# A change to a kernel

A Trainium2 kernel in raw Bass. Each change is traced through the code before it is run; then its result is given, and at the end why.

## The inputs

From the reference program:

~~~python
D_MODEL = 1024
BATCH = 1
SEQ = 256
DEPTH = 1
M_HEADS = 4
M_HEAD_DIM = D_MODEL // (2 * M_HEADS)
M_CHUNK = 64
CONV_W = 4
A_HEADS = 8
A_KV_GROUPS = 2
A_HPG = A_HEADS // A_KV_GROUPS
A_HEAD_DIM = D_MODEL // (2 * A_HEADS)
CMP_BLOCK = 32
CMP_STRIDE = 16
SEL_BLOCK = 64
SEL_TOP_N = 16
WINDOW = 512
Q_BLOCK = 128
FORCED_BONUS = 1e3
NUM_BUCKETS = 32
MAX_DISTANCE = 128
N_EXPERTS = 32
TOP_K = 4
D_EXPERT = D_MODEL
SWIGLU_LIMIT = 7.0
SWIGLU_ALPHA = 1.702
EXPERT_ROWS = 128
EPS = 1e-6
D_MIX = M_HEADS * M_HEAD_DIM + A_HEADS * A_HEAD_DIM
SPLIT_SIZES = (
    M_HEADS * M_HEAD_DIM,
    M_HEADS * M_HEAD_DIM,
    M_HEADS * M_HEAD_DIM,
    M_HEADS * M_HEAD_DIM,
    M_HEADS,
    M_HEADS,
    A_HEADS * A_HEAD_DIM,
    A_KV_GROUPS * A_HEAD_DIM,
    A_KV_GROUPS * A_HEAD_DIM,
    A_KV_GROUPS * A_HEAD_DIM,
    A_KV_GROUPS * A_HEAD_DIM,
    A_KV_GROUPS * A_HEAD_DIM,
    A_KV_GROUPS * A_HEAD_DIM,
    A_HEADS * 3,
)
D_IN = sum(SPLIT_SIZES)
IDX_DIM = 64
def setup_inputs(seed=0):
    out = dict(first_inputs(seed))
    for name, value in second_inputs(seed + 1).items():
        if name != "x":
            out[name + "_2"] = value
    return out
def setup_inputs(seed=0):
    import zlib
    import numpy as np
    out = dict(_drawn_inputs(seed))
    spreads = {}
    factors = {'g_post_ffn': 4.075,
     'pos_cmp_k': 200.0,
     'b_router': 4.311,
     'b_up': 8.0,
     'b_down': 8.0,
     'ada_b_2': 8.0,
     'q_norm_g_2': 8.0,
     'k_norm_g_2': 8.0,
     'idx_k_ln_g_2': 83.279,
     'idx_k_ln_b_2': 200.0,
     'conv_b_2': 8.0,
     'd_skip_2': 5.772,
     'ssm_norm_g_2': 3.676,
     'a_log_2': 29.384}
    for name, (base, spread) in spreads.items():
        noise = np.random.default_rng([zlib.crc32(name.encode()), seed]).standard_normal(out[name].shape)
        drawn = base * np.exp(spread * noise) if base else spread * noise
        out[name] = jnp.asarray(drawn.astype(out[name].dtype))
    for name, factor in factors.items():
        out[name] = (out[name] * factor).astype(out[name].dtype)
    return out
~~~

## The kernel

This version passes the check below. Parts that the changes do not touch are left out, as marked.

~~~python
import itertools
import math
from contextlib import ExitStack, nullcontext
import numpy as np
import concourse.bass as bass
from concourse import mybir
F32 = mybir.dt.float32
F32R = mybir.dt.float32r
BF16 = mybir.dt.bfloat16
I32 = mybir.dt.int32
ALU = mybir.AluOpType
ACT = mybir.ActivationFunctionType
AX = mybir.AxisListType
P = 128
SEQ = 256
TT = SEQ // P
D = 1024
# ... lines 18 to 21 left out
AH, AD = 8, 64
CMP_BLOCK, CMP_STRIDE = 32, 16
NCMP = (SEQ - CMP_BLOCK) // CMP_STRIDE + 1
NBUCKET, MAXDIST = 32, 128
NE, TOPK = 32, 4
# ... lines 27 to 33 left out
SH, SP, SG, SN = 32, 64, 4, 128
# ... lines 35 to 45 left out
C_ID, C_ONES, C_TRI, C_TRIS, C_ZERO, C_CM, C_CMT, C_IOTA = (i * P for i in range(8))
# ... lines 47 to 53 left out
C_W = C_SUM4 + 32
# ... lines 55 to 69 left out
    for at, rot in ((C_FREQ, ROT), (C_FREQ + ROT // 2, IROT)):
# ... lines 71 to 91 left out
    for name, (at, n) in rows.items():
# ... lines 93 to 140 left out
class Steps:
# ... lines 142 to 145 left out
    def link(self, eng, ins):
        self.n += 1
        ins.then_inc(self.order, 1)
        eng.wait_ge(self.order, self.n)
    def done(self, eng, ins, sem):
        n = self.counts.get(sem.name, 0) + 1
        self.counts[sem.name] = n
        ins.then_inc(sem, 1)
        eng.wait_ge(sem, n)
def two_layers(nc, A, cst_in, c32_in, out):
    with ExitStack() as ctx:
        sems = {}
        def sb(name, shape, dt=F32, at=ctx):
            return at.enter_context(nc.sbuf_tensor(name, shape, dt))
        def sm(name):
            if name not in sems:
                sems[name] = nc.alloc_semaphore(name)
            return sems[name]
# ... lines 164 to 166 left out
        ps = ctx.enter_context(nc.psum_tensor("ps", [P, 8, 512], F32))
        cst = sb("cst", [P, C_W])
# ... lines 169 to 172 left out
        rstd = sb("rstd", [P, SEQ])
# ... lines 174 to 179 left out
        idn = cst[:, C_ID:C_ID + P]
        ones = cst[:, C_ONES:C_ONES + P]
# ... lines 182 to 189 left out
        ROWS, TOTAL = 96, SEQ * TOPK
        y_dram = nc.dram_tensor("y_dram", (TOTAL + ROWS, D), F32).ap()
        V = Steps(sm("dve_order"))
# ... lines 193 to 200 left out
        def load_slab(sp, n, spec, stream=""):
# ... lines 202 to 231 left out
        def columns_by_tokens(pe, n, bank, src=None, first=True, last=True):
# ... lines 233 to 239 left out
        def half_slab(pe, n, j2, bank, src, come=None):
# ... lines 241 to 269 left out
        def norm_squares(act, src, sq, tiles, after=None):
# ... lines 271 to 274 left out
        def norm_sums(pe, sq, bank, signal, ready, first, per=1):
# ... lines 276 to 347 left out
        with nc.Block() as block:
            @block.sync
            def _(sp):
                sp.dma_start(xtok, A["x"].rearrange("(t p) d -> p t d", p=P)).then_inc(sm("x_in"), 16)
# ... lines 352 to 354 left out
            def _(pool):
                n = N_OF["in", "kv"]
                pool.wait_ge(sm(f"slab_ready{n % len(slots)}"), slab_count(SLABS1, n))
                pool.dma_start(bgate[:], bass.AP(A["b_gates"].tensor, 0, [[0, P], [1, 8]])).then_inc(sm("small_in"), 16)
                for par in range(2):
                    at = slice(64 * par, 64 * par + 64)
                    every = bass.ds(par, CMP_BLOCK // 2, step=2)
                    for dst, name in ((wck, "w_cmp_k"), (wcv, "w_cmp_v")):
                        pool.dma_start(dst[at, :, :], A[name][every].rearrange("l d e -> d l e")).then_inc(sm("small_in"), 16)
                pool.wait_ge(sm("cst_in"), 16)
                pool.dma_start(y_dram[0:TOTAL, :].rearrange("(p a) d -> p a d", p=P),
                               cst[:, 0:D].unsqueeze(1).to_broadcast([P, TOTAL // P, D])).then_inc(sm("rows_filled"), 16)
                pool.dma_start(wr[:], A["w_router"].rearrange("(k p) e -> p k e", p=P)).then_inc(sm("router_in"), 16)
                pool.dma_start(br[:], A["b_router"]).then_inc(sm("router_in"), 16)
# ... lines 369 to 372 left out
            def _(act):
                act.dma_start(cst[:], cst_in).then_inc(sm("cst_in"), 16)
                for rows, where in ((rows1, R1), (rows2, R2), (rows3, R3)):
                    for vec, (at, n) in where.items():
                        act.dma_start(rows[at:at + n, :], A[vec]).then_inc(sm("rows_in"), 16)
                for kind, name in enumerate(("pos_cmp_k", "pos_cmp_v")):
                    for par in range(2):
                        at = 72 + CMP_BLOCK // 2 * kind
                        act.dma_start(rows2[at:at + CMP_BLOCK // 2, 64 * par:64 * par + 64],
                                      A[name][bass.ds(par, CMP_BLOCK // 2, step=2)]).then_inc(sm("rows_in"), 16)
                act.dma_start(relb[:], A["rel_bias"]).then_inc(sm("c32_in"), 16)
# ... lines 384 to 429 left out
                def exps(u):
                    b, t = UNITS[u]
                    act.wait_ge(sm("logits_ready"), u + 1)
                    L = L1 if t else L0
                    for sl in range(AH):
                        ins = act.activation(L[:, sl, :], L[:, sl, :], ACT.Exp, bias=nmax[:, b, t, sl:sl + 1],
# ... lines 436 to 469 left out
                for h in range(MH):
                    act.activation(LM1[:, h, :], LM1[:, h, :], ACT.Exp, bias=nM[:, 1, h:h + 1])
                    ins = act.activation(LM0[:, h, :], LM0[:, h, :], ACT.Exp, bias=nM[:, 0, h:h + 1])
# ... lines 473 to 507 left out
            def _(pe):
# ... lines 509 to 544 left out
                def turn(u, first, last):
                    for r in range(first, last):
                        dst = ps[:, TURN_BANK[u][r], :]
                        for i in range(4):
# ... lines 549 to 551 left out
                            else:
                                b, t, s, q = ROUNDS[u][r]
                                L = L1 if t else L0
# ... lines 555 to 708 left out
            def _(dve):
                f = gt[:, :, MH:8]
                def logits(u):
# ... lines 712 to 716 left out
                    L = L1 if t else L0
# ... lines 718 to 721 left out
                def probs(u):
                    b, t = UNITS[u]
                    L = L1 if t else L0
# ... lines 725 to 732 left out
                def conv(m, h):
                    dve.wait_ge(sm("in_taken"), 7 + 2 * m + h)
                    for j in (2 * h, 2 * h + 1):
                        dst = qkT[:, 4 * m + j, :]
                        V.link(dve, dve.tensor_scalar(dst, zc[:, j, 0:SEQ], col("conv_qk", 4 * m + j), None, ALU.mult))
                        for tap in range(1, 4):
                            ins = dve.scalar_tensor_tensor(dst, zc[:, j, tap:tap + SEQ], col("conv_qk", 8 * tap + 4 * m + j),
# ... lines 740 to 742 left out
                            else:
                                V.link(dve, ins)
# ... lines 745 to 761 left out
                for k in range(KT):
                    dve.scalar_tensor_tensor(hT[:, k, :], xT[:, k, :], gain[:, k:k + 1], rstd[:], ALU.mult, ALU.mult)\
# ... lines 764 to 767 left out
                for swapped in range(2):
                    if swapped:
                        dve.wait_ge(sm("kvx_in"), 64)
                    for kind in range(2):
                        for par in range(2):
                            half = slice(64 * par, 64 * par + 64)
# ... lines 774 to 789 left out
                for g in range(2):
                    V.link(dve, dve.tensor_copy(kcm[:, g, :], ps[:, 7, g * NCMP:(g + 1) * NCMP]))
                    ins = dve.tensor_copy(vcm[:, g, :], ps[0:NCMP, 7, AD * (g + 1):AD * (g + 2)])
                    (V.done(dve, ins, sm("kcm_ready")) if g else V.link(dve, ins))
# ... lines 794 to 801 left out
                V.link(dve, dve.tensor_tensor(LM1, spread, cst[:, C_ZERO:C_ZERO + SEQ].unsqueeze(1)
                                              .to_broadcast([P, MH, SEQ]), ALU.add))
                V.done(dve, dve.tensor_tensor(LM0, spread[:, :, 0:P], cst[:, C_CM:C_CM + P].unsqueeze(1)
# ... lines 805 to 815 left out
                for par in range(2):
                    heads = slice(4 * par, 4 * par + 4)
# ... lines 818 to 820 left out
                    ins = dve.scalar_tensor_tensor(Lc[:, 1, heads, :], sc[:, 1], AD ** -0.5,
                                                   TB[:, heads, bass.ds(31, NCMP, step=16)], ALU.mult, ALU.add)
                    (V.done(dve, ins, sm("c_copied")) if par else V.link(dve, ins))
# ... lines 824 to 829 left out
                for t in range(TT):
                    ok = cst[:, C_VALC + t * NCMP:C_VALC + (t + 1) * NCMP].unsqueeze(1).to_broadcast([P, AH, NCMP])
# ... lines 832 to 837 left out
                    ins = dve.tensor_tensor(Lc[:, t], Lc[:, t], esum[:, 2, t, :].unsqueeze(2)
                                            .to_broadcast([P, AH, NCMP]), ALU.mult)
                    (V.done(dve, ins, sm("pc_ready")) if t == TT - 1 else V.link(dve, ins))
# ... lines 841 to 868 left out
        PER = -(-SEQ // ROWS)
        UPS, DOWNS = 8, 4
        EXPERT_SEMS = ("b3_in router_in h2_turned h2t_ready routed sel_ready counted count_ready places_summed "
                       "gate_ready gate_turned gt_ready b_part b_rest h2l_ready router_logits router_exp hot_ready "
# ... lines 873 to 879 stand in the diff
        gT = wr[0:NE].rearrange("p k e -> p (k e)")
        moe = ctx.enter_context(ExitStack())
        raw_more = sb("raw_more", [P, 2, 2 * D], at=moe)
        raw = [half for slot in slots for half in (slot[:, 0:4].rearrange("p k n -> p (k n)"), slot[:, 4:8].rearrange("p k n -> p (k n)"))] \
# ... lines 884 to 895 stand in the diff
        def load_down(sp, e, d, sem):
            src = A["w_down"][bass.ds(e, 1), 2 * d * P:2 * (d + 1) * P, :].rearrange("a (f p) n -> p (a f) n", p=P)
            sp.dma_start(raw[UPS + d].rearrange("p (f n) -> p f n", f=2), src).then_inc(sem, 16)
        with ExitStack() as pe_:
            h2h = sb("h2h", [P, TT, D], F32R, at=pe_)
            h2l = sb("h2l", [P, TT, D], F32R, at=pe_)
            hot = sb("hot", [P, TT, TOTAL], F32R, at=pe_)
            row_id = sb("row_id", [P, TOTAL], at=pe_)
            gate = sb("gate", [P, TT, NE], at=pe_)
# ... lines 905 to 908 left out
            sel = sb("sel", [P, TT, NE], at=pe_)
            place = sb("place", [P, TT, NE], at=pe_)
            place4 = sb("place4", [P, TT, 8], at=pe_)
            mine = row_id[:, 0:TT * TOPK * NE].rearrange("p (t j e) -> p t j e", t=TT, j=TOPK)
# ... lines 913 to 919 left out
            last_slab = {n % len(slots): n for n in range(len(SLABS1))}
            two = lambda a, i: a[:, 2 * i:2 * i + 2, :].rearrange("p k t -> p (k t)")
            with nc.Block() as block:
                @block.sync
# ... lines 924 to 930 stand in the diff
                        load_down(sp, 0, d, sm(f"raw_in{UPS + d}"))
                    for n, slot in sorted((n, slot) for slot, n in last_slab.items()):
                        sp.wait_ge(sm("slab_used"), n + 1)
                        for j in (2 * slot, 2 * slot + 1):
# ... lines 935 to 943 left out
                def _(pe):
# ... lines 945 to 968 left out
                    def turn(t):
                        for k in range(KT):
                            mm = pe.transpose(ps[:, 2 * t + k // 4, (k % 4) * P:(k % 4 + 1) * P],
                                              hT[:, k, t * P:(t + 1) * P], idn)
# ... lines 973 to 976 left out
                    for t in range(TT):
                        dst = ps[:, 4, SEQ + t * NE:SEQ + (t + 1) * NE]
                        pe.matmul(dst, parts[:, t * P:(t + 1) * P], cst[:, C_SEL3:C_SEL3 + NE], start=True, stop=False)
                        mm = pe.matmul(dst, cst[0:1, C_ONES:C_ONES + P], br[:], start=False, stop=True)
# ... lines 981 to 984 left out
                    for t in range(TT):
                        mm = pe.matmul(ps[0:NE, 6, SEQ:SEQ + 1], sel[:, t, :], cst[:, C_ONES:C_ONES + 1],
                                       start=(t == 0), stop=(t == TT - 1))
                    mm.then_inc(sm("counted"), 1)
                    tris = cst[:, C_TRIS:C_TRIS + P]
                    here = [ps[:, 5, t * NE:(t + 1) * NE] for t in range(TT)]
                    pe.matmul(here[0], tris, sel[:, 0, :], start=True, stop=False)
                    pe.wait_ge(sm("count_ready"), 1)
                    before = cnt.to_broadcast([NE, P])
                    pe.matmul(here[0], before, cst[0:NE, C_TRIS:C_TRIS + NE], start=False, stop=True)
                    pe.matmul(here[1], tris, sel[:, 1, :], start=True, stop=False)
# ... lines 996 to 1004 stand in the diff
                            ks = range(4 * group, 4 * group + 4)
                            for t in range(TT):
                                pe.wait_ge(sm("h2l_ready"), TT)
                                pe.wait_ge(sm("hot_ready"), 2 * h + t + 1)
# ... lines 1009 to 1019 left out
                    for t in range(TT):
                        mm = pe.transpose(ps[0:NE, 6, t * P:(t + 1) * P], gate[:, t, :], idn)
# ... lines 1022 to 1024 left out
                    pe.matmul(ps[:, 4, 0:24], mrows[:], cst[0:96, C_SUM4:C_SUM4 + 24], start=True, stop=True)\
                        .then_inc(sm("mod_turned"), 1)
                @block.scalar
                def _(act):
                    S.done(act, act.activation(rstd[:, 0:1], cst[:, C_ONES:C_ONES + 1], ACT.Sqrt), sm("root_there"))
# ... lines 1030 to 1061 left out
                    for n in range(2 * KT):
                        act.wait_ge(sm("rows_picked"), n + 1)
                        h, k = divmod(n, KT)
                        if n in (9, 15):
                            at = slice(0, 2 * NE if n == 9 else NE)
# ... lines 1067 to 1069 left out
                               sm("rows_copied"))
                @block.vector
                def _(dve):
                    V.done(dve, dve.tensor_tensor(gain[:], mod[:, 16:24], colv("g_post_mix"), ALU.mult), sm("gain_ready"))
# ... lines 1074 to 1080 stand in the diff
                    norm_rstd(dve, 4, (sm("x_summed"), 2))
                    both = rstd[:].unsqueeze(1).to_broadcast([P, 2, SEQ])
                    for i in range(KT // 2):
                        pair = slice(2 * i, 2 * i + 2)
# ... lines 1085 to 1089 left out
                    for k in range(KT):
                        dve.scalar_tensor_tensor(hT[:, k, :], xT[:, k, :], gain[:, k:k + 1], rstd[:], ALU.mult, ALU.mult)\
# ... lines 1092 to 1096 left out
                    for t in range(TT):
                        V.link(dve, dve.max(top[:, t, :], lg[:, t, 0:NE]))
                        V.link(dve, dve.memset(top[:, t, TOPK:], -2e38))
                        V.link(dve, dve.match_replace(rep[:, t, :], top[:, t, :], lg[:, t, :], -3e38))
                    V.done(dve, dve.tensor_single_scalar(sel[:], rep[:, :, 0:NE], -3e38, ALU.is_equal), sm("sel_ready"))
# ... lines 1102 to 1110 left out
                    V.link(dve, dve.scalar_tensor_tensor(place[:], ps[:, 5, 0:TT * NE].rearrange("p (t e) -> p t e", t=TT), 1.0,
                                                         sel[:], ALU.add, ALU.mult))
                    for t in range(TT):
                        V.link(dve, dve.max(place4[:, t, :], place[:, t, :]))
                    V.link(dve, dve.tensor_scalar(place4[:], place4[:], 1.0, None, ALU.subtract))
                    for h in range(2):
                        at = slice(512 * h, 512 * h + 512)
                        for t in range(TT):
                            V.link(dve, dve.tensor_scalar(hot[:, t, at], row_id[:, at], place4[:, t, 0:1], None, ALU.is_equal))
                            for j in range(1, TOPK):
                                ins = dve.scalar_tensor_tensor(hot[:, t, at], row_id[:, at], place4[:, t, j:j + 1],
                                                               hot[:, t, at].bitcast(F32), ALU.is_equal, ALU.add)
                                (V.done(dve, ins, sm("hot_ready")) if j == TOPK - 1 else V.link(dve, ins))
# ... lines 1124 to 1128 left out
                    V.link(dve, dve.tensor_tensor(rep[:, :, 0:NE], rep[:, :, 0:NE], sel[:], ALU.mult))
                    V.link(dve, dve.tensor_reduce(gsum, rep[:, :, 0:NE], AX.X, ALU.add))
                    V.link(dve, dve.reciprocal(gsum, gsum))
                    V.done(dve, dve.tensor_tensor(gate[:], rep[:, :, 0:NE], gsum.unsqueeze(2)
                                                  .to_broadcast([P, TT, NE]), ALU.mult), sm("gate_ready"))
# ... lines 1134 to 1143 stand in the diff
                        for j in range(TOPK):
                            V.link(dve, dve.scalar_tensor_tensor(mine[:, t, j, :], place[:, t, :], place4[:, t, j:j + 1],
# ... lines 1146 to 1151 stand in the diff
                    dve.wait_ge(sm("mod_turned"), 3)
                    V.link(dve, dve.tensor_tensor(mod2[:], ps[:, 4, 0:24], colv("ada_b_2"), ALU.add))
        xg = sb("xg", [P, KT, ROWS], at=moe)
        one3 = sb("one3", [3 * NE, 32], BF16, at=moe)
        gl = sb("gl", [P, 3, 256], at=moe)
        li = sb("li", [P, 3, 256], at=moe)
        sg = sb("sg", [P, 3, 256], at=moe)
        aT = sb("aT", [P, KT, ROWS], at=moe)
        ye = sb("ye", [P, 3, 256], at=moe)
        got = sb("got", [P, TT, 3, D], at=moe)
# ... lines 1162 to 1167 stand in the diff
        PLACES = (3, 2, 1, 0)
        BUFFER = {3: 0, 2: 1, 1: 2, 0: 0}
        def flagged(eng):
            return eng.If(eng.value_load(flag[0:1, 0:1], min_val=0, max_val=1))
        with nc.Block() as block:
            s = lambda tag, name: sm(tag + name)
            @block.sync
            def _(sp):
# ... lines 1176 to 1189 left out
                with flagged(sp):
                    sp.wait_ge(s("", "down_used"), NE * DOWNS)
                    with sp.Fori(0, NE) as e:
                        for r in range(PER):
                            n = e * PER + r
                            for k in range(UPS):
                                load_up(sp, e, k, s("more_", f"raw_in{k}"))
                            sp.wait_ge(s("more_", "up_used"), n * UPS + UPS)
                            for d in range(DOWNS):
                                load_down(sp, e, d, s("more_", f"raw_in{UPS + d}"))
                    sp.wait_ge(s("more_", "down_used"), NE * PER * DOWNS)
# ... lines 1201 to 1204 left out
            def _(pool):
                def fetch(tag, j):
                    for t in range(TT):
                        pool.indirect_dma_start(got[:, t, BUFFER[j], :], None, y_dram[0:TOTAL, :],
# ... lines 1209 to 1215 stand in the diff
                with flagged(pool):
                    pool.wait_ge(s("", "added"), TT * TOPK)
                    pool.wait_ge(s("more_", "ye_stored"), 32 * NE * PER)
                    for j in PLACES:
                        if j == 0:
                            pool.wait_ge(s("more_", "added"), TT)
                        fetch("more_", j)
            @block.tensor
            def _(pe):
# ... lines 1225 to 1240 left out
                def turn(tag, n):
                    pe.wait_ge(s(tag, "act_ready"), n + 1)
                    for u in range(3):
                        for c in range(2):
                            b = 2 * u + c
                            mm = pe.transpose(ps[:, 3 + b // 4, (b % 4) * P:(b % 4 + 1) * P], gl[:, u, c * P:(c + 1) * P], idn)
                    mm.then_inc(s(tag, "act_turned"), 1)
                def down(tag, n):
                    pe.wait_ge(s(tag, "aT_ready"), n * 2 + 2)
                    pe.wait_ge(s(tag, "ye_copied"), n + 1)
                    for f in range(KT):
                        if f % 2 == 0:
                            pe.wait_ge(s(tag, f"raw_in{UPS + f // 2}"), n * 16 + 16)
                        w = raw[UPS + f // 2][:, (f % 2) * D:(f % 2 + 1) * D]
                        for u in range(3):
                            for q, _, block_of, part in TILES[u]:
                                mm = pe.matmul(ps[32 * q:32 * q + 32, 5 + u, 0:256], aT[:, f, 32 * block_of:32 * block_of + 32],
# ... lines 1258 to 1269 stand in the diff
                    pe.wait_ge(s("", "lin_ready"), i + 1)
# ... lines 1271 to 1288 stand in the diff
                        mm = pe.matmul(sums[:, k, t * P:(t + 1) * P], acc[:, t, k * P:(k + 1) * P], diag[:, t, :],
                                       start=True, stop=True)
                    if k % 2 == 1:
                        mm.then_inc(sm("sum_turned"), 1)
                norm_sums(pe, sq, 0, "x_summed", "sq_ready", KT)
            @block.scalar
            def _(act):
                def start_of(e, r):
                    return act.value_load(first_row[0:1, bass.ds(e + r * (NE + 1), 1)], min_val=0, max_val=TOTAL)
                def rows(tag, e, r):
                    act.activation(one3[:], sel3[:, bass.ds(e, 1)].to_broadcast([3 * NE, 32]), ACT.Copy)\
                        .then_inc(s(tag, "xg_ready"), 1)
                    act.activation(xg[:], xsel[:, :, bass.ds(start_of(e, r), ROWS)], ACT.Copy).then_inc(s(tag, "xg_ready"), 1)
                def sigmoid(tag, n):
                    act.wait_ge(s(tag, "glu_ready"), n + 1)
                    act.activation(sg[:], gl[:], ACT.Sigmoid, scale=ALPHA).then_inc(s(tag, "sig_ready"), 1)
                def turned(tag, n):
                    act.wait_ge(s(tag, "act_turned"), n + 1)
                    flat = bank2(3)[:, 0:6 * P].rearrange("p (b t) -> p b t", b=6)
                    act.activation(aT[:, 0:6, :], flat[:, :, 0:ROWS], ACT.Copy).then_inc(s(tag, "aT_ready"), 1)
                    act.activation(aT[:, 6:8, :].rearrange("p c (u t) -> p u c t", u=3),
                                   flat[:, :, ROWS:].rearrange("p (u c) t -> p u c t", u=3), ACT.Copy)\
                        .then_inc(s(tag, "aT_ready"), 1)
                def store(tag, e, r, n):
                    row = start_of(e, r)
                    act.wait_ge(s(tag, "ye_copied"), n + 2)
                    act.dma_start(y_dram[bass.ds(row, ROWS), 0:768], ye[0:ROWS].rearrange("p u n -> p (u n)"))\
                        .then_inc(s(tag, "ye_stored"), 16)
                    act.dma_start(y_dram[bass.ds(row, ROWS), 768:D].rearrange("(u p) n -> p u n", u=3), ye[ROWS:P])\
                        .then_inc(s(tag, "ye_stored"), 16)
                rows("", 0, 0)
                sigmoid("", 0)
                rows("", 1, 0)
                with act.Fori(0, NE - 1) as i:
                    turned("", i)
                    sigmoid("", i + 1)
# ... lines 1325 to 1331 stand in the diff
                        for r in range(PER):
                            n = e * PER + r
                            sigmoid("more_", n)
                            turned("more_", n)
                            rows("more_", e + (r + 1) // PER, (r + 1) % PER)
# ... lines 1337 to 1343 stand in the diff
                S.done(act, act.activation(ssq[:], ssq[:], ACT.Sqrt), sm("ssq_root"))
                norm_squares(act, xT, sq, range(KT), ("x2_ready", 0))
                norm_root(act, 4)
                for k in range(KT):
# ... lines 1348 to 1351 left out
            def _(dve):
                def swiglu(tag, n):
                    dve.wait_ge(s(tag, "up_used"), n * UPS + UPS)
                    dve.tensor_scalar(gl[:], ps[:, 0:3, 0:256], LIMIT, None, ALU.min).then_inc(s(tag, "glu_ready"), 1)
                    dve.tensor_scalar(li[:], ps[:, 0:3, 256:512], LIMIT, -LIMIT, ALU.min, ALU.max).then_inc(s(tag, "lin_ready"), 1)
                    dve.wait_ge(s(tag, "glu_ready"), n + 1)
                    dve.wait_ge(s(tag, "lin_ready"), n + 1)
                    dve.scalar_tensor_tensor(li[:], li[:], 1.0, gl[:], ALU.add, ALU.mult).then_inc(s(tag, "act_linked"), 1)
                    dve.wait_ge(s(tag, "act_linked"), n + 1)
                    dve.wait_ge(s(tag, "sig_ready"), n + 1)
                    dve.tensor_tensor(gl[:], li[:], sg[:], ALU.mult).then_inc(s(tag, "act_ready"), 1)
                def copy_y(tag, n):
                    dve.wait_ge(s(tag, "down_used"), n * DOWNS + DOWNS)
                    dve.tensor_copy(ye[:], ps[:, 5:8, 0:256]).then_inc(s(tag, "ye_copied"), 1)
# ... lines 1366 to 1384 stand in the diff
                copy_y("", 0)
                with dve.Fori(1, NE - 1) as i:
                    swiglu("", i + 1)
                    dve.wait_ge(s("", "ye_stored"), i * 32)
# ... lines 1389 to 1401 stand in the diff
                            n = e * PER + r
                            swiglu("more_", n)
                            copy_y("more_", n)
                            dve.wait_ge(s("more_", "ye_stored"), n * 32 + 32)
                            dve.memset(li[:], 0.0).then_inc(s("more_", "ye_emptied"), 1)
                            dve.wait_ge(s("more_", "ye_emptied"), n + 1)
                    add("more_", 3)
                    add("more_", 2)
                    add("more_", 1)
                    add_bias("more_")
                    add("more_", 0)
                V.link(dve, dve.tensor_tensor(gain[:], mod[:, 40:48], colv("g_post_ffn"), ALU.mult))
                dve.wait_ge(sm("ssq_ready"), TT)
                V.done(dve, dve.tensor_scalar(ssq[:], ssq[:], 1.0 / D, EPS, ALU.mult, ALU.add), sm("ssq_mean"))
                dve.wait_ge(sm("ssq_root"), 1)
                V.link(dve, dve.reciprocal(ssq[:], ssq[:]))
                for t in range(TT):
                    V.done(dve, dve.tensor_scalar(diag[:, t, :], idn, ssq[:, t:t + 1], None, ALU.mult), sm("diag_ready"))
# ... lines 1420 to 1425 left out
                for k in range(KT):
                    dve.scalar_tensor_tensor(hT[:, k, :], xT[:, k, :], gain[:, k:k + 1], rstd[:], ALU.mult, ALU.mult)\
                        .then_inc(sm("h_scaled"), 1)
        moe.close()
        retire(" ".join(n for n in list(sems) if n in EXPERT_SEMS or n.startswith("more_")))
# ... lines 1431 to 1471 left out
        def unit_by_columns(pe, u, bank, src, srcs, groups=(range(KT),), come=None):
# ... lines 1473 to 1491 left out
        pos = sb("pos", [P, TT], I32, at=att2)
        posf = sb("posf", [P, TT], at=att2)
        if True:
            with nc.Block() as block:
# ... lines 1496 to 1500 left out
                def _(act):
                    for name, (at, w) in BC.items():
                        act.dma_start(bc[:, at:at + w], bass.AP(A[name].tensor, 0, [[0, P], [1, w]]))\
                            .then_inc(sm("bc_in"), 16)
                    with nc.allow_non_contiguous_dma("256 positions"):
                        act.dma_start(pos[:], A["positions_2"].rearrange("(t p) a -> p (t a)", p=P)).then_inc(sm("pos_in"), 16)
# ... lines 1507 to 1515 left out
                def _(pe):
                    for u in range(U_ZA):
                        n, c = divmod(u, 2)
# ... lines 1519 to 1550 left out
        with ExitStack() as pi:
# ... lines 1552 to 1588 left out
            with nc.Block() as block:
# ... lines 1590 to 1594 left out
                def _(pool):
                    G.done(pool, pool.memset(taps[:], 0.0), sm("taps_zero"))
                    for i in range(HALVES - ZHALVES):
                        pool.wait_ge(sm("half_taken"), ZHALVES + i + 1)
                        c = xbc[:, 2 * i:2 * i + 2, :]
                        for tap in range(3):
                            ins = pool.tensor_tensor(c, c, taps[:, i % 2, tap], ALU.add)
# ... lines 1602 to 1606 left out
                def _(act):
                    taken = [0]
                    def silu(i):
                        act.wait_ge(sm("b_conv_ready"), i + 1)
                        for j in range(2):
                            k = 2 * i + j
                            ins = act.activation(xbc[:, k, :], xbc[:, k, :], ACT.Silu, bias=col("conv_b_2", k))
                        S.done(act, ins, sm("b_silu_ready"))
                    def take(count):
                        for _ in range(count):
# ... lines 1617 to 1623 left out
                            else:
# ... lines 1625 to 1629 left out
                                for j in range(2):
                                    for tap in range(4):
                                        late = 3 - tap
                                        dst = taps[:, i % 2, tap, j, late:] if late else xbc[:, 2 * i + j, :]
                                        ins = act.activation(dst, src[:, j, 0:SEQ - late], ACT.Copy,
# ... lines 1635 to 1655 left out
                    def exps(t):
                        act.wait_ge(sm("b_logits"), t + 1)
                        L = A1 if t else A0
                        for h in range(QH):
                            ins = act.activation(L[:, h, :], L[:, h, :], ACT.Exp, bias=nm2[:, t, h:h + 1],
# ... lines 1661 to 1679 left out
                def _(pe):
# ... lines 1681 to 1702 left out
                    def turn(t, s_):
                        L = A1 if t else A0
# ... lines 1705 to 1750 left out
                def _(dve):
# ... lines 1752 to 1792 left out
                    for t in range(TT):
# ... lines 1794 to 1796 left out
                        for h in range(IH):
                            src = ps[:, 6 + h % 2, (h // 2) * w:(h // 2) * w + w]
                            dst = s_ if h == 0 else tmp[:, 0:w]
                            ins = dve.tensor_scalar(dst, src, 0.0, wix[:, t, h:h + 1], ALU.max, ALU.mult)
# ... lines 1801 to 1815 left out
                        L = A1 if t else A0
# ... lines 1817 to 1821 left out
                    for t in range(TT):
                        L = A1 if t else A0
# ... lines 1824 to 1840 left out
        with ExitStack() as pj:
# ... lines 1842 to 1866 left out
            with nc.Block() as block:
# ... lines 1868 to 1989 left out
                def _(dve):
# ... lines 1991 to 2012 left out
                    for t in range(TT):
                        yv = y[:, t, :].rearrange("p (h q) -> p h q", h=SH)
                        ins = dve.tensor_tensor(yv, xs[:, t, :].rearrange("p (h q) -> p h q", h=SH),
# ... lines 2016 to 2081 left out
        with ExitStack() as pk:
# ... lines 2083 to 2086 left out
            with nc.Block() as block:
# ... lines 2088 to 2131 left out
                def _(act):
                    for i in range(8):
                        act.wait_ge(sm("y_turned"), i + 1)
                        for j in range(2):
                            kk = 2 * i + j
                            ins = act.activation(yh[:, kk, :], ps[:, i % 4, j * SEQ:(j + 1) * SEQ], ACT.Copy,
# ... lines 2138 to 2215 left out
~~~

## The check

Each version is built for the chip and then run in the instruction-level simulator with its race detector on. The run must end, and the outputs must be finite and agree with the reference within bounds. A version can fail by a data race, a semaphore race, a deadlock, NaN or inf, wrong values, a read of memory that it has not written, or a refusal by the build. The simulator fills memory that was never written with NaN and refuses most reads of bytes that still belong to an earlier tile.

## Change 1, to the kernel above

~~~diff
--- before.py
+++ after.py
@@ -873,7 +873,7 @@
                        "rows_picked rows_copied root_there ysq_ready ysum_ready y_scaled gain_ready x1sq_ready x1_ready "
                        "parts_made parts_copied totals_summed "
                        "xg_ready up_used down_used glu_ready lin_ready act_linked sig_ready act_ready act_turned aT_ready "
-                       "ye_emptied ye_copied ye_stored bdn_in added bias_summed bias_added "
+                       "hot31_ready hot31_turned ye_emptied ye_copied ye_stored bdn_in added bias_summed bias_added "
                        "ssq_ready ssq_mean ssq_root diag_ready sum_turned").split() \
             + [f"raw_in{j}" for j in range(UPS + DOWNS)] \
             + [f"got{j}{t}" for j in range(TOPK) for t in range(TT)]
@@ -884,12 +884,14 @@
             + [raw_more[:, j, :] for j in range(2)]
         dest = sb("dest", [P, TT, TOPK], I32, at=moe)
         gate4 = sb("gate4", [P, TT, TOPK], at=moe)
-        bdn = sb("bdn", [NE, D], at=moe)
+        low_high = sb("low_high", [P, D], at=moe)
+        bdn = low_high[0:NE, :]
+        last_row, last_gate, gate0 = [rstd[:, TT * i:TT * i + TT] for i in range(3)]
         xsel = sb("xsel", [P, KT, TOTAL + ROWS], at=moe)
         bup = sb("bup", [3 * NE, 2 * DE], BF16, at=moe)
         sel3 = sb("sel3", [3 * NE, NE + 1], BF16, at=moe)
         flag = sb("flag", [1, 1], I32, at=moe)
-        first_row = sb("first_row", [1, PER * (NE + 1)], I32, at=moe)
+        first_row = rstd[0:1, 32:32 + PER * (NE + 1)].bitcast(I32)
         def load_up(sp, e, k, sem):
             src = A["w_up"][bass.ds(e, 1), k * P:(k + 1) * P, :].rearrange("a p n -> p (a n)")
             sp.dma_start(raw[k], src).then_inc(sem, 16)
@@ -924,7 +926,7 @@
                 def _(sp):
                     for n in range(N_OF["in", "o"] + 1 + SLOTS, len(SLABS1)):
                         load_slab(sp, n, SLABS1[n])
-                    sp.dma_start(bdn[:], A["b_down"]).then_inc(sm("bdn_in"), 16)
+                    sp.dma_start(bdn, A["b_down"]).then_inc(sm("bdn_in"), 16)
                     for part in range(3):
                         sp.dma_start(b3[NE * part:NE * part + NE, :], A["b_up"]).then_inc(sm("b3_in"), 16)
                     for d in (2, 3):
@@ -996,9 +998,8 @@
                     pe.matmul(here[1], ones, sel[:, 0, :], start=False, stop=False)
                     pe.matmul(here[1], before, cst[0:NE, C_TRIS:C_TRIS + NE], start=False, stop=True)\
                         .then_inc(sm("places_summed"), 1)
-                    pe.matmul(ps[0:1, 7, 0:NE], cst[:, C_ONES:C_ONES + 1], sel[:, 0, :], start=True, stop=False)
-                    pe.matmul(ps[0:1, 7, 0:NE], cst[:, C_ONES:C_ONES + 1], sel[:, 1, :], start=False, stop=True)\
-                        .then_inc(sm("totals_summed"), 1)
+                    pe.matmul(ps[:, 7, 0:NE], ones, sel[:, 0, :], start=True, stop=False)
+                    pe.matmul(ps[:, 7, 0:NE], ones, sel[:, 1, :], start=False, stop=True).then_inc(sm("totals_summed"), 1)
                     mod(17, 4)
                     for h in range(2):
                         for group in range(2):
@@ -1074,7 +1075,6 @@
                     V.link(dve, dve.memset(sel3[:, NE:], 0.0))
                     V.link(dve, dve.tensor_copy(sel3[:, 0:NE], cst[0:3 * NE, C_SEL3:C_SEL3 + NE]))
                     V.link(dve, dve.memset(lg[:, :, NE:], -2e38))
-                    V.link(dve, dve.memset(first_row[:], 0))
                     for i in range(TOTAL // P):
                         V.link(dve, dve.tensor_scalar(row_id[:, i * P:(i + 1) * P], cst[:, C_IOTA:C_IOTA + P], float(i * P),
                                                       None, ALU.add))
@@ -1134,10 +1134,14 @@
                     dve.wait_ge(sm("totals_summed"), 1)
                     V.link(dve, dve.tensor_reduce(fl, ps[0:1, 7, 0:NE], AX.X, ALU.max))
                     V.link(dve, dve.tensor_single_scalar(flag[:], fl, float(ROWS), ALU.is_gt))
+                    V.link(dve, dve.memset(first_row, 0))
                     for r in range(PER):
                         V.link(dve, dve.tensor_scalar(first_row[:, r * (NE + 1):r * (NE + 1) + NE], ps[0:1, 5, 0:NE],
                                                       float(r * ROWS), float(TOTAL), ALU.add, ALU.min))
                     V.link(dve, dve.memset(xsel[:, :, TOTAL:], 0.0))
+                    V.link(dve, dve.tensor_scalar(last_row, place[:, :, NE - 1], ps[:, 7, NE - 1:NE], float(-TOTAL - 1),
+                                                  ALU.add, ALU.add))
+                    V.link(dve, dve.tensor_copy(last_gate, gate[:, :, NE - 1]))
                     V.link(dve, dve.tensor_copy(dest[:], place4[:, :, 0:TOPK]))
                     V.link(dve, dve.tensor_scalar(place4[:], place4[:], 1.0, None, ALU.add))
                     for t in range(TT):
@@ -1146,6 +1150,7 @@
                                                                  gate[:, t, :], ALU.is_equal, ALU.mult))
                     V.link(dve, dve.tensor_reduce(gate4[:].rearrange("p t j -> p (t j)"),
                                                   mine.rearrange("p t j e -> p (t j) e"), AX.X, ALU.add))
+                    V.link(dve, dve.scalar_tensor_tensor(gate0, last_row, 0.0, gate4[:, :, 0], ALU.is_lt, ALU.mult))
                     rest(2, NE)
                     dve.wait_ge(sm("gate_turned"), 1)
                     V.link(dve, dve.tensor_copy(gT[:], ps[0:NE, 6, 0:SEQ]))
@@ -1162,6 +1167,8 @@
         ssq = sb("ssq", [P, TT], at=moe)
         acc = hT[:].rearrange("p k t -> p (k t)").rearrange("p (t d) -> p t d", t=TT)
         diag = gl[:, 0, :].rearrange("p (t n) -> p t n", t=TT)
+        picks = sb("picks", [ROWS, TT * P], at=moe)
+        picks3 = low_high[ROWS:P, 0:3 * TT * P].rearrange("p (u n) -> p u n", u=3)
         sq = xsel[:].rearrange("p k r -> p (k r)")[:, 0:KT * SEQ].rearrange("p (k t) -> p k t", k=KT)
         sums = ps[:, 4:8, :].rearrange("p b (h t) -> p (b h) t", h=2)
         TILES = [[(q, u, q, u) for q in range(3)] + [(3, u, u, 3)] for u in range(3)]
@@ -1209,7 +1216,7 @@
                                                 bass.IndirectOffsetOnAxis(dest[:, t, j:j + 1], 0))\
                             .then_inc(s(tag, f"got{j}{t}"), 16)
                 for j in PLACES:
-                    pool.wait_ge(s("", "ye_stored"), 32 * (NE - j))
+                    pool.wait_ge(s("", "ye_stored"), 32 * (NE - max(j, 1)))
                     if j == 0:
                         pool.wait_ge(s("", "added"), TT)
                     fetch("", j)
@@ -1258,12 +1265,30 @@
                                                w[:, 256 * part:256 * part + 256], start=(f == 0), stop=(f == KT - 1))
                         if f % 2 == 1:
                             mm.then_inc(s(tag, "down_used"), 1)
-                def down_bias(tag):
-                    for t in range(TT):
-                        for h in range(2):
-                            mm = pe.matmul(ps[:, 2 * t + h, :], gT[:, t * P:(t + 1) * P], bdn[:, 512 * h:512 * h + 512],
-                                           start=True, stop=True)
-                    mm.then_inc(s(tag, "bias_summed"), 1)
+                def down_bias(banks, last):
+                    for b in banks:
+                        t, h = divmod(b, 2)
+                        mm = pe.matmul(ps[:, b, :], gT[:, t * P:(t + 1) * P], bdn[:, 512 * h:512 * h + 512],
+                                       start=True, stop=last, skip_group_check=not last)
+                    return mm
+                def last_rows():
+                    for t in range(TT):
+                        at = slice(t * P, (t + 1) * P)
+                        pe.matmul(ps[:, 2 * t, :], picks[:, at], ye[0:ROWS, 0:2, :].rearrange("p u n -> p (u n)"),
+                                  start=False, stop=True, skip_group_check=True)
+                        pe.matmul(ps[:, 2 * t + 1, 0:256], picks[:, at], ye[0:ROWS, 2, :], start=False, stop=True,
+                                  skip_group_check=True)
+                        for u in range(3):
+                            mm = pe.matmul(ps[:, 2 * t + 1, 256:512], picks3[:, u, at], ye[ROWS:P, u, :], start=False,
+                                           stop=(u == 2), skip_group_check=True)
+                        mm.then_inc(s("", "bias_summed"), 1)
+                pe.wait_ge(sm("hot31_ready"), TT)
+                for t in range(TT):
+                    at = slice(256 + t * P, 256 + (t + 1) * P)
+                    pe.matmul(ps[0:ROWS, 5, at], li[:, t, 0:ROWS], idn, start=True, stop=True)
+                    for u in range(3):
+                        mm = pe.matmul(ps[ROWS:P, 5 + u, at], li[:, t, 32 * u:32 * u + 32], idn, start=True, stop=True)
+                mm.then_inc(sm("hot31_turned"), 1)
                 up("", 0)
                 with pe.Fori(0, NE - 1) as i:
                     pe.wait_ge(s("", "glu_ready"), i + 1)
@@ -1271,18 +1296,21 @@
                     up("", i + 1, lambda: turn("", i))
                     down("", i)
                 turn("", NE - 1)
+                pe.wait_ge(sm("bdn_in"), 16)
+                down_bias(range(3), False)
                 down("", NE - 1)
-                pe.wait_ge(sm("bdn_in"), 16)
-                down_bias("")
+                down_bias(range(3, 4), False)
+                pe.wait_ge(s("", "ye_copied"), NE + 1)
+                last_rows()
                 with flagged(pe):
-                    pe.wait_ge(s("", "added"), TT * TOPK)
+                    pe.wait_ge(s("", "bias_added"), TT)
                     with pe.Fori(0, NE) as e:
                         for r in range(PER):
                             n = e * PER + r
                             up("more_", n)
                             turn("more_", n)
                             down("more_", n)
-                    down_bias("more_")
+                    down_bias(range(4), True).then_inc(s("more_", "bias_summed"), 1)
                 pe.wait_ge(sm("diag_ready"), TT)
                 for k in range(KT):
                     for t in range(TT):
@@ -1325,7 +1353,7 @@
                     rows("", i + 2, 0)
                     store("", i, 0, i)
                 turned("", NE - 1)
-                store("", NE - 1, 0, NE - 1)
+                act.activation(sg[:, 0, 0:1], cst[:, C_ONES:C_ONES + 1], ACT.Sqrt).then_inc(s("", "sig_ready"), 1)
                 with flagged(act):
                     rows("more_", 0, 0)
                     with act.Fori(0, NE) as e:
@@ -1337,7 +1365,7 @@
                             store("more_", e, r, n)
                     act.wait_ge(s("more_", "added"), TT * TOPK)
                 for t in range(TT):
-                    act.wait_ge(s("", "added"), TT * (TOPK - 1) + t + 1)
+                    act.wait_ge(s("", "bias_added"), t + 1)
                     S.done(act, act.activation(sq[:, 4 * t:4 * t + 4, :].rearrange("p k t -> p (k t)"), acc[:, t, :], ACT.Square,
                                                accum_out=ssq[:, t:t + 1]), sm("ssq_ready"))
                 act.wait_ge(sm("ssq_mean"), 1)
@@ -1366,19 +1394,26 @@
                 def add(tag, j):
                     for t in range(TT):
                         dve.wait_ge(s(tag, f"got{j}{t}"), 16)
+                        weight = gate0[:, t:t + 1] if j == 0 and not tag else gate4[:, t, j:j + 1]
                         if j == PLACES[0]:
-                            ins = dve.tensor_scalar(acc[:, t, :], got[:, t, BUFFER[j], :], gate4[:, t, j:j + 1], None, ALU.mult)
+                            ins = dve.tensor_scalar(acc[:, t, :], got[:, t, BUFFER[j], :], weight, None, ALU.mult)
                         else:
                             dve.wait_ge(s(tag, "added"), TT * PLACES.index(j) - TT + t + 1)
-                            ins = dve.scalar_tensor_tensor(acc[:, t, :], got[:, t, BUFFER[j], :], gate4[:, t, j:j + 1],
+                            ins = dve.scalar_tensor_tensor(acc[:, t, :], got[:, t, BUFFER[j], :], weight,
                                                            acc[:, t, :], ALU.mult, ALU.add)
                         ins.then_inc(s(tag, "added"), 1)
                 def add_bias(tag):
-                    dve.wait_ge(s(tag, "bias_summed"), 1)
-                    for t in range(TT):
-                        dve.wait_ge(s(tag, "added"), TT * (TOPK - 1) - TT + t + 1)
+                    for t in range(TT):
+                        dve.wait_ge(s(tag, "bias_summed"), 1 if tag else t + 1)
+                        dve.wait_ge(s(tag, "added"), TT * (TOPK - 1 if tag else TOPK) - TT + t + 1)
                         dve.tensor_tensor(acc[:, t, :], acc[:, t, :], bank2(2 * t), ALU.add).then_inc(s(tag, "bias_added"), 1)
                         dve.wait_ge(s(tag, "bias_added"), t + 1)
+                for t in range(TT):
+                    V.done(dve, dve.tensor_scalar(li[:, t, 0:ROWS], cst[:, C_IOTA:C_IOTA + ROWS], last_row[:, t:t + 1],
+                                                  last_gate[:, t:t + 1], ALU.is_equal, ALU.mult), sm("hot31_ready"))
+                dve.wait_ge(sm("hot31_turned"), 1)
+                V.link(dve, dve.tensor_copy(picks[:], ps[0:ROWS, 5, 256:512]))
+                V.link(dve, dve.tensor_copy(picks3, ps[ROWS:P, 5:8, 256:512]))
                 dve.memset(ye[:], 0.0).then_inc(s("", "ye_copied"), 1)
                 swiglu("", 0)
                 swiglu("", 1)
@@ -1389,13 +1424,12 @@
                     copy_y("", i)
                 add("", 3)
                 add("", 2)
+                add("", 1)
                 dve.wait_ge(s("", "ye_stored"), (NE - 1) * 32)
                 copy_y("", NE - 1)
-                add("", 1)
+                add("", 0)
                 add_bias("")
-                add("", 0)
                 with flagged(dve):
-                    dve.wait_ge(s("", "ye_stored"), NE * 32)
                     dve.memset(ye[:], 0.0).then_inc(s("more_", "ye_copied"), 1)
                     with dve.Fori(0, NE) as e:
                         for r in range(PER):
~~~

### Trace

1. Hunks in order.
- a. Names `hot31_ready`, `hot31_turned` join `EXPERT_SEMS`.
- b. `bdn` becomes `low_high[0:NE, :]`; `last_row`, `last_gate`, `gate0` are `rstd` columns 0:2, 2:4, 4:6.
- c. `first_row` becomes `rstd[0:1, 32:131]` as I32 (`PER` = 3, 3 × 33 = 99).
- d. The `bdn` DMA takes the view.
- e. Totals matmul writes `ps[:, 7, 0:NE]` on 128 partitions.
- f. The `first_row` memset moves later; `last_row`, `last_gate`, `gate0` are computed.
- g. New `picks` [96, 256]; `picks3` is `low_high[96:128, 0:768]`.
- h. Pool waits for `ye_stored` at `32 * (NE - max(j, 1))`.
- i. PE: prologue into banks 5 to 7, columns 256:512; `down_bias(banks, last)`; `last_rows`; flagged wait on `bias_added`.
- j. ACT: last `store` replaced by a Sqrt into `sg[:, 0, 0:1]`; final wait on `bias_added`.
- k. DVE: `gate0` weight, new `add_bias` waits, `li` one-hot, `picks` copies, reordered tail, `ye_stored` wait removed in the flagged branch.

2. `rstd` reuse. The last printed reader in the router block is the `hT` loop on DVE, reading `rstd[:]`. The router logits follow from `hT`, and the writes to `last_row` and `first_row` come after `totals_summed`, which follows `sel_ready`. The ACT write `rstd[:, 0:1]` under `root_there` precedes the norm. In the expert block ACT's `value_load` of `first_row` precedes `norm_root` on ACT, and the bodies of `norm_rstd` and `norm_root` are left out. Columns 0:6 and 32:131 are disjoint and within 256.

3. `last_row` value. `place` is position + 1 where selected, else 0. For expert 31, position = rank + (1024 − cnt31), so place + cnt31 − 1025 = rank. An unselected token gives cnt31 − 1025 ≤ −769, negative. The pointer scalar `ps[:, 7, 31:32]` is fp32 in PSUM, read after `dve.wait_ge(sm("totals_summed"), 1)`. `place4[:, t, 0]` is the largest place, hence expert 31 when chosen, so `gate0` is 0 exactly then. `mod(17, 4)` follows on PE; its bank and the use at lines 1009 to 1019 are left out.

4. Prologue. DVE writes `li[:, t, 0:96]`, `hot31_ready` reaches 2, PE waits for 2. For each t the matmul with M = 96 writes quadrants 0 to 2 of bank 5; the three with M = 32 write quadrant 3 of banks 5, 6, 7. All use K = 128, one row tile, each a single start/stop group. For t = 1 `start=True` clears the bits and leaves the t = 0 data. DVE waits on `hot31_turned` 1, then copies with `V.link`. Both copies start at partitions 0 and 96, one PSUM input each. Next PE access to banks 5 to 7 is `down("", 0)`, which waits on `ye_copied` 1, given by the memset issued after both links. `swiglu("", 0)` rewrites `li` after the same wait. `bdn` (partitions 0:32) and `picks3` (96:128) share no byte.

5. `down_bias(range(3), False)` writes banks 0 to 2 after `turn("", 31)`, which waits on `act_ready` 32; that multiply follows waits on `glu_ready` and `lin_ready` 32, the last readers of those banks. Bank 3 is read by `turned("", 31)`; `down("", 31)` waits on `aT_ready` 64 before `down_bias(range(3, 4), False)`.

6. `last_rows` accumulation. Each of banks 0 to 3 got one `start=True` matmul over 128 partitions and 512 columns. `down` starts groups in banks 5 to 7 only. The Trainium skill, "PSUM — Partial Sum Buffer", states that a matmul without the first flag adds where the bit is set, so the rows add onto the bias. `ye_copied` reaches 33 with `copy_y("", 31)` (memset 1, copies 0 to 31). Columns: `ye[0:96, 0:2]` is 0:512, `ye[0:96, 2]` is 512:768, `ye[96:128, u]` is 768:1024 for rows 32u to 32u+31, matching `store`.

7. Row tiles in bank `2 * t + 1`. The `picks` matmul has operands on partitions 0:96; the next three have operands on partitions 96:128, row position 96. Both write all four quadrants of bank 1 (t = 0) and bank 3 (t = 1), at columns 0:256 and 256:512, back to back, with no wait between them. The same page states that different row tiles may not write one bank at once, that software must synchronise them, and that disjoint columns do not help. Its warning: the measurement was for row tiles of one tiling mode, and here a K = 96 matmul sits beside K = 32 ones; for mixed modes the Trainium skill does not say. The pair is unordered by any semaphore, so a bank conflict is possible, not established. The three u matmuls share one row tile and run in program order.

8. Gather j = 0. Pool now waits on `ye_stored` 992 instead of 1024. It fetches rows of expert 31 that are no longer stored. `y_dram[0:TOTAL]` was filled from `cst[:, 0:D]`, which holds eight 128-column constants; the weight 0 removes them provided they are finite, and their values are left out. All 31 stores (two DMAs of 16 each) are complete at 992, so no write is in flight. For j = 1 the count is 992 as before; for j = 3, 928, with stores 29 and 30 in flight as before the change.

9. DVE tail. `added` goes 2, 4, 6 over j = 3, 2, 1. Pool's j = 0 fetch needs `added` 2 and `ye_stored` 992, neither depends on `copy_y("", 31)`. `add("", 0)` waits on `added` 5, 6 and brings it to 8. `add_bias` waits on `bias_summed` t + 1 and `added` 7, 8. For t = 0 DVE reads banks 0, 1 while PE writes 2, 3. ACT's Square waits on `bias_added` t + 1. No cycle appears.

10. The new Sqrt writes `sg[:, 0, 0:1]`. The last reader is the multiply giving `act_ready` 32; PE's `turn` waits on it, and `turned("", 31)` waits on `act_turned` 32 before the Sqrt is issued. The last writer, `sigmoid("", 31)`, completed before that multiply (`sig_ready` 32). Its increment makes 33, after the wait for 32 was passed, ordered by the same chain. No wait names 33.

11. Removed waits. `store("", 31)` takes its `ye_copied` wait and 32 counts of `ye_stored`; both waits for 1024 were changed. In the flagged branch the memset of `ye` follows `bias_summed` 2, which ends PE's reads of `ye`, and `ye_stored` 992. Flagged PE waits on `bias_added` 2, after the reads of banks 0 to 3. There the next write of `sg` by `sigmoid("more_", 0)` has no direct wait on the Sqrt's increment; it waits for `glu_ready`, behind `rows("more_", 0, 0)` on ACT, `up` on PE and `swiglu` on DVE, and it comes only if an expert exceeds 96 rows, which the scaled `b_router` could cause. The flagged `add("more_", 3)` overwrites `acc`, so truncated picks do not matter.

12. Space grows by 1 KiB for `picks` and shrinks by `first_row`; the total cannot be formed.

13. Weighing. Values, counts and first writes close. The open fault is step 7: matmuls from row positions 0 and 96 into one bank with nothing between them, executed on every run. The `sg` write of step 11 needs the flag and has the chain that ends in its `glu_ready` wait before it. A pass remains plausible if mixed tile sizes are not counted as concurrent; the forecast is a PSUM bank conflict in `last_rows`.

Verdict before the run: it fails with a data race (chance of passing: 45 in 100).

### Result

The version failed with a data race.

~~~text
PsumBankConflict: PSUM bank conflict (core 0): PE WRITE(ps) and the earlier PE WRITE(ps) both use PSUM bank 3, partitions 0-31, and nothing orders them: the earlier instruction is PE instruction #7540 and engine PE is only synchronized with PE instructions through #7539. PSUM collision: two Tensor Engine matmuls from different row tiles (stationary operands at SBUF partitions 0 and 96, tiling mode 32x128) write the same PSUM bank quadrant (partitions 0-127 and 0-127) without ordering. The PE array runs different row tiles of one tiling mode concurrently; on trn2 this is NRT error 1004 (PSUM_COLLISION) at 4 or more fp32 columns per matmul and silently wrong sums at 1-2 columns.
Prior Instruction I-3025 :  PE Matmult out=[dt.float32@ps_set+1536:[[4096, 128], [1, 512]]] in=[dt.float32@low_high_set+512:[[1024, 32], [1, 512]], dt.float32@wr_set+128:[[256, 32], [1, 128]]] start_tensor_calc=True stop_tensor_calc=False tile_size=(32, 128) tile_position=(0, 0) 
Current Instruction I-3034 :  PE Matmult out=[dt.float32@ps_set+1792:[[4096, 128], [1, 256]]] in=[dt.float32@ye_set+73728:[[768, 32], [1, 256]], dt.float32@low_high_set+98432:[[1024, 32], [1, 128]]] start_tensor_calc=False stop_tensor_calc=False tile_size=(32, 128) tile_position=(96, 0) 
~~~

## Trying a fix

The prior write is the `down_bias(range(3, 4), False)` matmul into bank 3: `bdn` and `gT` lie on partitions 0:32, so its tile is (32, 128) at row 0. The current one is the `picks3` matmul of `last_rows` for t = 1, u = 0, from `ye[96:128]`, the same mode at row 96. This is not step 7's pair. The wait for `ye_copied` at `NE + 1` covers PE only through the last matmul of `down("", NE - 1)`, #7539; the bias matmul is #7540, issued after it. Bank 1's bias precedes `down`, hence is covered. The change's late bank 3 call set this off. A repair can put that write before an awaited completion. Issuing it before `down`, once `turned` has released bank 3, reuses the existing chain without another semaphore.

~~~diff
--- before.py
+++ after.py
@@ -1299,6 +1299,7 @@
                 pe.wait_ge(sm("bdn_in"), 16)
                 down_bias(range(3), False)
+                pe.wait_ge(s("", "aT_ready"), 2 * NE)
+                down_bias(range(3, 4), False)
                 down("", NE - 1)
-                down_bias(range(3, 4), False)
                 pe.wait_ge(s("", "ye_copied"), NE + 1)
                 last_rows()
~~~

The wait for `aT_ready` 64 is the one `down` already makes, so it adds no cycle and follows ACT's reads of bank 3. The bias then completes before the last `down_used`, which `copy_y` awaits before `ye_copied` 33. `last_rows` is thus ordered after it, as in bank 1. The K = 96 and K = 32 pairs passed for t = 0. No space or counts change. Hidden value faults in the tail, or in the flagged branch, remain the main risk. Chance of passing: 85 in 100.

The patched version passed the check.

The pass confirms that with the bank 3 bias matmul issued before `down("", NE - 1)` the existing chain orders it ahead of `last_rows`; the patched version was not run on a chip. The order is real, so this is a cure. It gives up the overlap of that bias matmul with `copy_y("", NE - 1)`. Whether the flagged branch ran is not shown. No other printed place needs the same move.

## Why change 1 failed

The rule comes from the message and from the Trainium skill, "PSUM — Partial Sum Buffer": different row tiles of one tiling mode must not write one bank quadrant unsynchronised. Before the change the bias matmuls, all at row 0, had no `last_rows` behind them, so no matmul at row 96 wrote banks 0 to 3 after them. On a chip (not run) an overlap gives error 1004. A wait for a DVE copy and seven matmuls lie between the two; whether they would overlap is not shown.

The trace in hindsight. The outcome was reached by a neighbouring cause. Step 7 had the rule, bank 3 and the row-96 writer, but paired it with the K = 96 `picks` matmul. That mixed-mode pair stands unchanged in the patched version, which passes, so the checker does not count it; this settles nothing about the chip. Steps 5 and 6 never asked what signals the bank 3 bias write complete.

Step 13, "Values, counts and first writes close", holds as far as the patched version shows. Its naming of the step 7 pair as the open fault is not borne out. The `sg` write of step 11, with no direct wait on the Sqrt, remains there too. Steps 2, 3 and 8 rested in part on left-out lines.

To carry over. When a change adds matmuls whose operands start at another partition into a bank already written by the PE, list every earlier writer of that bank that shares a 32-partition quadrant of the output, with its tile size and row position. For each writer of the same mode at a different row, check that a semaphore chain or an explicit drain covers that very instruction, not just the one issued before it.
